# A change to a kernel

A Trainium2 kernel in Tile for eight cores. Each change is traced through the code before it is run; then its result is given, and at the end why.

## The inputs

From the reference program:

~~~python
D_MODEL = 1024
BATCH = 1
SEQ = 256
DEPTH = 2
HG_HEADS = 4
HG_DK = 64
HG_DV = 64
HG_CHUNK = 64
MLA_HEADS = 4
MLA_Q_RANK = 256
MLA_KV_RANK = 128
MLA_NOPE = 64
MLA_ROPE = 32
MLA_V = 64
MLA_QK = MLA_NOPE + MLA_ROPE
ROPE_BASE = 10000.0
CONV_CH = 256
CONV_K = 31
SB_HEADS = 4
SB_HEAD_DIM = 64
N_BRANCH = 4
BRANCH_W = 256
D_FF = 2816
FFN_CONV_K = 3
ATTN_BLOCK = 128
EPS = 1e-6
IN_COLS = (HG_HEADS * HG_DK, HG_HEADS * HG_DK, HG_HEADS * HG_DV, HG_HEADS * HG_DV,
           MLA_Q_RANK, MLA_KV_RANK, MLA_ROPE,
           2 * CONV_CH,
           SB_HEADS * SB_HEAD_DIM, SB_HEADS * SB_HEAD_DIM, SB_HEADS * SB_HEAD_DIM,
           N_BRANCH * D_MODEL)
D_IN = 4 * 256 + 256 + 128 + 32 + 512 + 3 * 256 + 4 * 1024
kernel_name = "hybrid_gated_parallel_mixer_block"
F32 = jnp.float32
_drawn_inputs = setup_float32
def setup_float32(seed: int = 0) -> dict:
    key = jax.random.key(0)
    ks = jax.random.split(key, 24)
    def nrm(k, shape, scale):
        return jax.random.normal(k, shape, F32) * scale
    def gain(k, shape):
        return 1.0 + 0.1 * jax.random.normal(k, shape, F32)
    res_scale = (2.0 * DEPTH) ** -0.5
    L = DEPTH
    return {
        "x": nrm(ks[0], (BATCH, SEQ, D_MODEL), 1.0),
        "g_mix": gain(ks[1], (L, D_MODEL)),
        "w_in": nrm(ks[2], (L, D_MODEL, D_IN), D_MODEL ** -0.5),
        "lb_logits": nrm(ks[3], (L, HG_HEADS * HG_DK), 0.5),
        "g_hg_out": gain(ks[4], (L, HG_DV)),
        "g_q_lat": gain(ks[5], (L, MLA_Q_RANK)),
        "w_uq": nrm(ks[6], (L, MLA_Q_RANK, MLA_HEADS * MLA_QK), MLA_Q_RANK ** -0.5),
        "g_kv_lat": gain(ks[7], (L, MLA_KV_RANK)),
        "w_ukv": nrm(ks[8], (L, MLA_KV_RANK, MLA_HEADS * (MLA_NOPE + MLA_V)), MLA_KV_RANK ** -0.5),
        "g_qk_q": gain(ks[9], (L, MLA_QK)),
        "g_qk_k": gain(ks[10], (L, MLA_QK)),
        "conv_w": nrm(ks[11], (L, CONV_K, CONV_CH), CONV_K ** -0.5),
        "conv_b": nrm(ks[12], (L, CONV_CH), 0.02),
        "conv_ln_g": gain(ks[13], (L, CONV_CH)),
        "conv_ln_b": nrm(ks[14], (L, CONV_CH), 0.02),
        "w_branch": nrm(ks[15], (L, N_BRANCH, BRANCH_W, D_MODEL), BRANCH_W ** -0.5),
        "w_out": nrm(ks[16], (L, D_MODEL, D_MODEL), D_MODEL ** -0.5 * res_scale),
        "g_ffn": gain(ks[17], (L, D_MODEL)),
        "w_up": nrm(ks[18], (L, D_MODEL, 2 * D_FF), D_MODEL ** -0.5),
        "ffn_conv_w": nrm(ks[19], (L, FFN_CONV_K, 2 * D_FF), FFN_CONV_K ** -0.5),
        "ffn_conv_b": nrm(ks[20], (L, 2 * D_FF), 0.02),
        "w_down": nrm(ks[21], (L, D_FF, D_MODEL), D_FF ** -0.5 * res_scale),
    }
def setup_float32(seed=0):
    import zlib
    import numpy as np
    out = dict(_drawn_inputs(seed))
    spreads = {}
    factors = {'lb_logits': 42.143,
     'g_q_lat': 7.816,
     'g_kv_lat': 4.979,
     'g_qk_q': 7.784,
     'g_qk_k': 7.972,
     'conv_b': 5.632,
     'conv_ln_b': 8.0,
     'ffn_conv_b': 5.069}
    for name, (base, spread) in spreads.items():
        noise = np.random.default_rng([zlib.crc32(name.encode()), seed]).standard_normal(out[name].shape)
        drawn = base * np.exp(spread * noise) if base else spread * noise
        out[name] = __import__('jax').numpy.asarray(drawn.astype(out[name].dtype))
    for name, factor in factors.items():
        out[name] = (out[name] * factor).astype(out[name].dtype)
    return out
def setup_inputs():
    return {k: jnp.asarray(v).astype(jnp.bfloat16) for k, v in setup_float32(0).items()}
~~~

## The kernel

This version passes the check below. Parts that the changes do not touch are left out, as marked.

~~~python
import contextlib
import ml_dtypes
import numpy as np
import concourse.bass as bass
import concourse.tile as tile
from concourse import mybir
BF = mybir.dt.bfloat16
F32 = mybir.dt.float32
F16 = mybir.dt.float16
ALU = mybir.AluOpType
ACT = mybir.ActivationFunctionType
AX = mybir.AxisListType
GROUPS = [list(range(8))]
EPS = 1e-6
S = 256
C_HQ, C_HF, C_HV, C_HG, C_CQ, C_CU, C_SQ, C_SK, C_SV, C_GL = 0, 256, 512, 768, 1024, 1440, 1952, 2208, 2464, 2720
FT = (128, 128, 96)
R96 = float(np.sqrt(96.0))
NH = 448 + 448 + 2
def input_shard_spec():
    return {}
def _tables():
# ... lines 23 to 34 left out
    for l in range(1, 8):
        H = 1 << (l - 1)
        low = [x for x in range(128) if (x // H) % 2 == 0]
        a = np.arange(64)
        same = (a[:, None] // H) == (a[None, :] // H)
# ... lines 40 to 46 left out
def kernel(tc, ins, outs):
# ... lines 48 to 52 left out
    SYNC = mybir.DependencyInfo(mybir.DependencyClass.Sync, mybir.DependencyReason.DATA)
    V, T_, Ac, G = nc.vector, nc.tensor, nc.scalar, nc.gpsimd
    MAN = {mybir.EngineType.PE, mybir.EngineType.DVE, mybir.EngineType.Activation, mybir.EngineType.Pool}
    def bc(ap, n, axis=1):
        sh = list(ap.shape)
        return ap.unsqueeze(axis).to_broadcast(sh[:axis] + [n] + sh[axis:])
    flat = lambda ap: ap.rearrange("p a b -> p (a b)")
# ... lines 60 to 65 left out
    ):
        cur = {}
        @contextlib.contextmanager
        def psum(name, a, m, t):
            with tc.psum_pool(name=name, bufs=1) as pool:
                old = dict(cur)
                cur.update(pool=pool, a=a, m=m, t=t)
                yield
                cur.update(old)
        def ps(shape, dt=F32, tag="a"):
            return cur["pool"].tile(shape, dt, tag=tag, bufs=cur[tag], name="ps_" + tag)
        def dep(d, other):
            tc.add_manual_dep(d.ins, other.ins.name, SYNC, reason="load order")
        chain = []
        def ld(out, in_, depth=3, hold=None):
            d = dma(out=out, in_=in_)
            if len(chain) >= depth:
                dep(d, chain[-depth])
            if hold is not None:
                dep(d, hold)
            chain.append(d)
            return d
        sd = nc.scalar.dma_start
        gd = nc.gpsimd.dma_start
        xtm = wk.tile([128, 2, 1024], BF, name="xtm")
        tI = wt.tile([128, 128], F32, name="tI")
        idf = tI[:]
        rowG = wt.tile([8, 128], BF, name="rowG")
        rowA = wt.tile([3, 128], BF, name="rowA")
        rowF = wt.tile([7, 2, 352], BF, name="rowF")
        fbg = wt.tile([1, 2, 352], BF, name="fbg")
        rowC = wt.tile([31, 2, 256], BF, name="rowC")
        rowL = wt.tile([6, 128], BF, name="rowL")
        rowQ = wt.tile([2, 128], BF, name="rowQ")
        rowK = wt.tile([2, 128], BF, name="rowK")
        onesb = wt.tile([128, 256], BF, name="onesb")
# ... lines 102 to 119 left out
        W = [dict(wp=wt.tile([128, 8, 512], BF, name=f"wp{l}")) for l in range(2)]
        def cols(l, c0, off, n, hold=None):
            d = dma(out=W[l]["wp"][:, :, c0:c0 + n], in_=win[l, :, bass.ds(off, n)].rearrange("(k p) c -> p k c", p=128))
            if hold is not None:
                dep(d, hold)
            return d
        def gate_tiles(l):
            w = W[l]
            w["gl"] = wt.tile([128, 8, 4, 128], BF, name=f"wgl{l}", tag="wgl")
            w["br"] = wt.tile([128, 8, 128], BF, name=f"wbr{l}", tag="wbr")
            w["out"] = wt.tile([128, 8, 128], BF, name=f"wout{l}", tag="wout")
        def load_gl(l, hold=None):
            for n in range(4):
                d = dma(out=W[l]["gl"][:, :, n, :], in_=win[l, :, bass.ds(pid * 128 + (C_GL + 1024 * n), 128)].rearrange("(k p) c -> p k c", p=128))
                if hold is not None:
                    dep(d, hold)
        def load_br(l):
            w = W[l]
            ld(w["br"][:], ins["w_branch"][l, :, :, bass.ds(pid * 128, 128)].rearrange("n (k p) c -> p (n k) c", p=128))
            ld(w["out"][:], ins["w_out"][l, :, bass.ds(pid * 128, 128)].rearrange("(k p) c -> p k c", p=128))
        def load_ffn(l):
            w = W[l]
            w["up"] = wt.tile([128, 8, 2, 352], BF, name=f"wup{l}", tag="wup")
            for h in range(2):
                for i in range(2):
                    ld(w["up"][:, 4 * i:4 * i + 4, h, :], ins["w_up"][l, 512 * i:512 * i + 512, bass.ds(pid * 352 + 2816 * h, 352)].rearrange("(k p) c -> p k c", p=128))
            w["dn"] = wt.tile([128, 3, 1024], BF, name=f"wdn{l}", tag="wdn")
            ld(w["dn"][:, 0:2, :], ins["w_down"][l, bass.ds(pid * 352, 256), :].rearrange("(k p) c -> p k c", p=128))
            ld(w["dn"][0:96, 2, :], ins["w_down"][l, bass.ds(pid * 352 + 256, 96), :])
        idb = wt.tile([128, 128], BF, name="idb")
        V.tensor_copy(idb[:], idf)
        onesf = wt.tile([128, 128], F32, name="onesf")
        V.memset(onesf[:], 1.0)
        idh = wt.tile([128, 128], F16, name="idh")
        G.tensor_copy(idh[:], idf)
        id2 = wt.tile([128, 128], F32, name="id2")
        G.tensor_scalar(id2[:], idf, 2.0, None, ALU.mult)
        powc = wt.tile([128, 8], F32, name="powc")
        G.memset(powc[:, 0:6], -0.5)
        G.memset(powc[:, 6:8], 0.5)
        xT = [ex.tile([128, 8, S], BF, name=f"xT{i}") for i in range(2)]
        ub = wt.tile([128, 6, 2 + S], BF, name="ub")
        G.memset(ub[:, :, 0:2], 0.0)
        rb = wt.tile([128, S], F32, name="rb")
        xown = wk.tile([128, 2, 128], BF, name="xown")
        def warm(n):
            pd = ps([128, S], F32, tag="t")
            for _ in range(n):
                T_.matmul(pd[:], onesb[:, 0:128], onesb[:], start=True, stop=True)
        colp = wt.tile([128, 8], F32, name="colp")
        ssx = wk.tile([128, 2], F32, name="ssx")
        junk = wk.tile([128, 1024], BF, name="junk")
        def x_prep():
            warm(10)
            ptc_ = ps([128, 8], BF, tag="t")
            T_.transpose(ptc_[:], rowG[:], idb[0:8, 0:8])
            V.tensor_copy(colp[:], ptc_[:])
            pts = [ps([128, 256], BF, tag=t) for t in "aamm"]
            for k in range(4):
                T_.transpose(pts[k][:, 0:128], xtm[:, 0, 128 * k:128 * k + 128], idb[:])
            for k in range(8):
                if k < 4:
                    pt = pts[k]
                else:
                    pt = ps([128, 256], BF, tag="aamm"[k - 4])
                    T_.transpose(pt[:, 0:128], xtm[:, 0, 128 * k:128 * k + 128], idb[:])
                T_.transpose(pt[:, 128:256], xtm[:, 1, 128 * k:128 * k + 128], idb[:])
                if k % 4 == 1:
                    Ac.activation(xT[0][:, k, :], pt[:], ACT.Copy, scale=colp[:, k:k + 1])
                else:
                    V.tensor_scalar(xT[0][:, k, :], pt[:], colp[:, k:k + 1], None, ALU.mult)
            for j in range(2):
                Ac.activation(junk[:], xtm[:, j, :], ACT.Square, accum_out=ssx[:, j:j + 1])
        def prep_ffn(l):
            w = W[l]
            pt = ps([128, 3, 8], BF, tag="t")
            for m in range(3):
                nc.tensor.transpose(pt[0:FT[m], m, 0:7], rowF[:, l, 128 * m:128 * m + FT[m]], idb[0:7, 0:7])
            fwf = wt.tile([128, 3, 7], F32, name=f"fwf{l}")
            nc.scalar.copy(fwf[:, 0:2, :], pt[:, 0:2, 0:7])
            nc.scalar.copy(fwf[0:96, 2, :], pt[0:96, 2, 0:7])
            w["fwf"] = fwf
        def prep_dg(l, eng):
            w = W[l]
            fwf = w["fwf"]
            dg = wt.tile([128, 3, 6, 128], BF, name=f"dg{l}")
            for m in range(3):
                n = FT[m]
                for i in range(6):
                    eng.tensor_scalar(dg[0:n, m, i, 0:n], idb[0:n, 0:n], fwf[0:n, m, i:i + 1], None, ALU.mult)
            w["dg"] = dg
        def keep_warm(rhs, ident, n):
            pd = ps([128, S], F32, tag="t")
            for _ in range(n):
                nc.tensor.matmul(pd[:], ident, rhs, start=True, stop=True)
        def allgather(dst, src, pattern="R p f -> S p R f", rearr=None):
            with tc.collective(replica_groups=GROUPS, shared_outs=[dst], sems=1) as cc:
                (recv,) = cc.sems
                if rearr:
                    inc = cc.remote_dma_broadcast_einops(dst, src, remote_sem=recv, rearrange=rearr)
                else:
                    inc = cc.remote_dma_broadcast_einops(dst, src, remote_sem=recv, repeat=pattern)
                cc.wait_inc(recv, inc, acquire=[dst])
        def send_x(pn, xold, g, dst, sname):
            gh = wk.tile([128, 1], F32, name="gh", bufs=2)
            nc.gpsimd.tensor_scalar(gh[:], g, 0.5, None, ALU.mult)
            xg = wk.tile([128, S], F32, name="xg", bufs=2)
            nc.gpsimd.tensor_scalar(xg[:], xold[:], g, None, ALU.mult)
            xs = ex.tile([128, S], BF, name="xs_" + sname)
            nc.vector.scalar_tensor_tensor(xs[:], pn[:], gh[:], xg[:], ALU.mult, ALU.add)
            x = wk.tile([128, S], F32, name="x_" + sname)
            nc.vector.scalar_tensor_tensor(x[:], pn[:], 0.5, xold[:], ALU.mult, ALU.add)
            sq = wk.tile([128, S], BF, name="xsq", bufs=2)
# ... lines 233 to 237 left out
            sss = ex.tile([128, 2], F32, name="sss_" + sname)
            nc.vector.tensor_copy(sss[:], pss[:])
            ssa = ex.tile([128, 8, 2], F32, name="ssa_" + sname)
# ... lines 241 to 247 left out
        def stats_a(sst):
            if len(sst.shape) == 3:
                ss = wk.tile([128, 2], F32, name="ss2", bufs=2)
                V.tensor_reduce(ss[:], sst.rearrange("p r f -> p f r"), AX.X, ALU.add)
                sst = ss[:]
            st = wk.tile([128, 2, 2], F32, name="stc", bufs=2)
            V.tensor_scalar(st[:, :, 1], sst, 1.0 / 1024, EPS, ALU.mult, ALU.add)
            i2 = G.tensor_tensor(st[:, :, 0], st[:, :, 1], powc[:, 0:2], ALU.pow)
            dgr = wk.tile([128, 2, 128], F32, name="dgr")
            return st, dgr, i2
        def stats_d(st, dgr):
            for j in range(2):
                V.tensor_scalar(dgr[:, j, :], idf, st[:, j, 0:1], None, ALU.mult)
        def stats_b(dgr):
            prb = ps([128, S], F32, tag="t")
            for j in range(2):
                T_.matmul(prb[:, 128 * j:128 * j + 128], onesf[:], dgr[:, j, :], start=True, stop=True)
            Ac.copy(rb[:], prb[:])
        def bload(name, l2, shape, dt=BF):
            t = wt.tile(shape, dt, name="p_" + name)
            gd(out=t[:], in_=l2)
            return t
        HALF = lambda h: slice(64 * h, 64 * h + 64)
        PER = [dict() for _ in range(4)]
        def cproj(dst, w, c0, X, k_list, first, last):
            for i, k in enumerate(k_list):
                T_.matmul(dst, w[:, k % 8, c0:c0 + 128], X(k), start=(first and i == 0), stop=(last and i == len(k_list) - 1))
        def arm_mla(l, X, sst, ys, gates, hold):
            P_ = PER[0]
# ... lines 277 to 280 left out
            if l == 0:
                P_["ukv"] = wt.tile([128, 2, 256], BF, name="wukv")
                uqx = P_["uq"] = wt.tile([128, 2, 2, 2, 128], BF, name="wuq")
                gkb = wt.tile([128, 2, 32], BF, name="gkb")
                gd(out=gkb[:], in_=ins["g_qk_k"][:, 64:96].partition_broadcast(128))
                P_["csk"] = wt.tile([128, 2, 64], F32, name="t_rope")
                P_["msk"] = wt.tile([128, 128], BF, name="t_mla")
                tq = wt.tile([128, S], F32, name="t_rq")
                dma(out=P_["ukv"][:, 0], in_=ins["w_ukv"][0, :, bass.ds(par * 256, 256)])
                def ld_uq(ll):
                    for m in range(2):
                        dma(out=uqx[:, ll, m, :, 0:96], in_=ins["w_uq"][ll, 128 * m:128 * m + 128, bass.ds(par * 192, 192)].rearrange("p (h c) -> p h c", h=2))
                ld_uq(0)
                dma(out=flat(P_["csk"][:]), in_=tabs[2][:, :])
                dma(out=tq[:], in_=tabs[4][:, :])
                dma(out=P_["msk"][:], in_=tabs[0][:, :])
                load_gl(0)
                dma(out=P_["ukv"][:, 1], in_=ins["w_ukv"][1, :, bass.ds(par * 256, 256)])
                ld_uq(1)
            msk, csk = P_["msk"], P_["csk"][:].rearrange("p j (a f) -> p j a f", a=2)
            v2 = lambda ap: ap.rearrange("p (a b) -> p a b", a=2)
            with tc.manual_schedule(engines=MAN), tc.sbuf_pool(name=f"mla{l}", bufs=1) as wk, psum(f"pmla{l}", 2, 2, 2):
                if l == 0:
                    x_prep()
                st, dgr, _ = stats_a(sst)
                v_ = st[:, :, 1]
                sm = wk.tile([128, 16], F32, name="m_sm")
                V.reciprocal(sm[:, 2:4], v_)
                V.tensor_scalar(sm[:, 12:14], v_, EPS, None, ALU.mult)
                V.tensor_scalar(sm[:, 8:10], v_, 96 * EPS * EPS, None, ALU.mult)
                pkv = ps([128, S], F32, tag="m")
                pkr = ps([128, 2, 32], F32, tag="m")
                pqs_ = [ps([128, S], F32, tag="a") for _ in range(2)]
                last = 15 if l == 0 else 7
                if l == 0:
                    xlo = wk.tile([128, 8, S], BF, name="xlo")
                xf_ = lambda k: X[:, k, :] if k < 8 else xlo[:, k - 8, :]
                def mkv(k):
                    T_.matmul(pkv[:], w[:, k % 8, 256:384], xf_(k), start=(k == 0), stop=(k == last))
                def mkr(k):
                    for j in range(2):
                        T_.matmul(pkr[:, j, :], xf_(k)[:, 128 * j:128 * j + 128], w[:, k % 8, 384:416], start=(k == 0 and j == 0), stop=(k == last and j == 1))
                def mq(m, k):
                    T_.matmul(pqs_[m][:], w[:, k % 8, 128 * m:128 * m + 128], xf_(k), start=(k == 0), stop=(k == last))
                if l == 0:
                    colL = P_["colL"] = wt.tile([128, 6], F32, name="colL")
                    colG = wt.tile([128, 4], F32, name="colG")
# ... lines 328 to 348 left out
                    QT = P_["QT"] = wt.tile([128, 2, S], F32, name="QT")
                    gk = P_["gk"] = wt.tile([128, 2, 2, 2, 32], F32, name="gk")
                    gkr = wt.tile([128, 2, 32], F32, name="gkr")
                    G.tensor_scalar(gkr[:], gkb[:], R96, None, ALU.mult)
                    xs2 = lambda ap: ap.rearrange("p (x f) -> p x f", x=2)
                    for ll in range(2):
# ... lines 355 to 357 left out
                        if ll == 0:
                            sw = lambda l2: [G.tensor_copy(uqx[:, l2, :, :, 96 + 16 * b:112 + 16 * b].rearrange("p m h c -> p (m h) c"), uqx[:, l2, :, :, 80 - 16 * b:96 - 16 * b].rearrange("p m h c -> p (m h) c")) for b in range(2)]
                            sw(0)
                lo = range(8, last + 1) if l == 0 else range(8)
                for k in lo:
# ... lines 363 to 368 left out
                cT = wk.tile([128, 768], BF, name="cT")
                cL = wk.tile([128, 768], BF, name="cL")
                cs = wk.tile([128, 768], BF, name="cs")
                KV = slice(512, 768)
                gkv = colL[:, 4 + l:5 + l]
                kr = wk.tile([128, 2, 32], F32, name="kr")
# ... lines 375 to 378 left out
                krs = wk.tile([128, 2, 32], F32, name="krs")
                G.tensor_tensor(krs[:], kr[:], kr[:], ALU.mult)
                rpk = wk.tile([128, 2, 2, 32], F32, name="rpk")
# ... lines 382 to 384 left out
                kre = wk.tile([128, 2, 32], F32, name="kre")
# ... lines 386 to 401 left out
                M = lambda m: slice(256 * m, 256 * m + 256)
                Ac.activation(cT[:, M(0)], pqs_[0][:], ACT.Copy, scale=gql(0))
                Ac.activation(cs[:, M(0)], pqs_[0][:], ACT.Square)
                dk = wk.tile([128, 6], F32, name="dk")
                rk6 = wk.tile([128, 8], F32, name="rk6")
# ... lines 407 to 410 left out
                kred = wk.tile([128, 2, 2, 32], F32, name="kred")
                zsq = wk.tile([128, 2, 2, 64], F32, name="zsq")
# ... lines 413 to 416 left out
                rk = v2(rk6[:, 0:4])
                V.scalar_tensor_tensor(cL[:, M(0)], pqs_[0][:], gql(0), cT[:, M(0)], ALU.mult, ALU.subtract)
                V.tensor_tensor(kred[:], bc(kre[:], 2, 2), bc(bc(rk6[:, 4:6], 32, 2), 2, 2), ALU.mult)
                Ac.activation(cT[:, M(1)], pqs_[1][:], ACT.Copy, scale=gql(1))
                V.scalar_tensor_tensor(cL[:, M(1)], pqs_[1][:], gql(1), cT[:, M(1)], ALU.mult, ALU.subtract)
                Ac.activation(cs[:, M(1)], pqs_[1][:], ACT.Square)
                if l == 0:
                    for ll in range(2):
                        Ac.activation(QT[0:64, ll, :], tq[0:64, :], ACT.Copy, scale=colG[0:64, 2 + ll:3 + ll])
                        Ac.activation(QT[64:128, ll, :], tq[64:128, :], ACT.Copy, scale=colG[64:128, ll:ll + 1])
                kf = wk.tile([128, 2, 2, 128], F32, name="kf")
                V.tensor_tensor(kf[:, :, :, 0:64], pz4[:, :, :, 0:64], bc(rk, 64, 3), ALU.mult)
                V.tensor_tensor(kf[:, :, :, 64:128], bc(kred[:].rearrange("p j d f -> p j (d f)"), 2, 2), bc(rk, 64, 3), ALU.mult)
                pqz = ps([128, 2, S], F32, tag="m")
# ... lines 431 to 437 left out
                qT = wk.tile([128, 2, S], F32, name="qT")
                qsq = wk.tile([96, 2, S], BF, name="qsq")
                Ac.activation(qsq[:], pqz[0:96], ACT.Square)
                kT = wk.tile([128, 2, S], F32, name="kT")
                ptk = ps([128, 2, 2, 128], F32, tag="a")
# ... lines 443 to 450 left out
                for j in range(2):
                    for h in range(2):
                        T_.matmul(pst[:, 4 + 2 * j + h:5 + 2 * j + h], qsq[:, h, 128 * j:128 * j + 128], onesb[0:96, 0:1], start=True, stop=True)
                V.scalar_tensor_tensor(sm[:, 10:12], pst[:, 2:4], 96 * EPS / 256, sm[:, 8:10], ALU.mult, ALU.add)
                qd = wk.tile([128, 2, 2], F32, name="qd")
                rq = wk.tile([128, 4], F32, name="rq")
                V.tensor_tensor(qd[:], v2(pst[:, 4:8]), bc(sm[:, 10:12], 2, 2), ALU.add)
                G.tensor_tensor(rq[:], flat(qd[:]), powc[:, 0:4], ALU.pow)
                e1 = wk.tile([128, 2], F32, name="e1")
                V.reciprocal(e1[:], rk6[:, 4:6])
                V.tensor_tensor(e1[:], e1[:], st[:, :, 0], ALU.mult)
                vm = wk.tile([128, 2, 2, 64], F16, name="vm")
                for j in range(2):
                    Ac.activation(vm[:, j], pz4[:, j, :, 64:128], ACT.Copy, scale=e1[:, j:j + 1])
                mx = wk.tile([128, 3, 2, 2], F32, name="mx")
                pe = wk.tile([128, 2, 384], F16, name="pe")
                pT = wk.tile([128, 2, 384], F16, name="pT")
                pscs = []
                for h in range(2):
                    psc = ps([128, 384], F32, tag="m" if h else "a")
                    T_.matmul(psc[:, 0:128], idb[:], msk[:], start=True, stop=False)
                    T_.matmul(psc[:, 256:384], idb[:], msk[:], start=False, stop=False)
                    T_.matmul(psc[:, 0:128], qT[:, h, 0:128], kT[:, h, 0:128], start=False, stop=False)
                    T_.matmul(psc[:, 128:256], qT[:, h, 128:256], kT[:, h, 0:128], start=False, stop=False)
                    T_.matmul(psc[:, 256:384], qT[:, h, 128:256], kT[:, h, 128:256], start=False, stop=True)
                    pscs.append(psc)
                SEG = (slice(0, 128), slice(128, 384))
# ... lines 478 to 484 left out
                for h in range(2):
# ... lines 486 to 488 left out
                    ptp[h] = ps([128, 384], F16, tag="t")
                    T_.transpose(ptp[h][:, 0:128], pe[:, h, 0:128], idh[:])
                    T_.transpose(ptp[h][:, 128:256], pe[:, h, 128:256], idh[:])
                    T_.transpose(ptp[h][:, 256:384], pe[:, h, 256:384], idh[:])
                    (V.tensor_copy if h else Ac.copy)(pT[:, h, :], ptp[h][:])
                pom = ps([128, S], F32, tag="a")
                for h in range(2):
                    T_.matmul(pom[HALF(h), :], vm[:, 0, h, :], pT[:, h, 0:256], start=True, stop=False)
                    T_.matmul(pom[HALF(h), 128:256], vm[:, 1, h, :], pT[:, h, 256:384], start=False, stop=True)
                Ac.copy(ys[:], pom[:])
                stats_d(st, dgr)
                stats_b(dgr)
                gates(1)
                if l == 0:
                    sw(1)
        def arm_hgrn(l, X, sst, ys, gates, hold):
            P_ = PER[1]
            w = W[l]["wp"]
            for c_, o_ in enumerate((C_HF, C_HQ, C_HV, C_HG)):
                cols(l, 128 * c_, par * 128 + o_, 128, hold if c_ == 0 else None)
            if l == 0:
                P_["tab"] = wt.tile([128, NH], BF, name="t_hg")
                dma(out=P_["tab"][:], in_=tabs[3][:, :])
                P_["gho"] = wt.tile([128, 2, 64], BF, name="gho")
                sd(out=P_["gho"][:], in_=ins["g_hg_out"][:, :].partition_broadcast(128))
                lbr = P_["lbr"] = wt.tile([2, 128], BF, name="lbr")
                sd(out=lbr[:], in_=ins["lb_logits"][:, bass.ds(par * 128, 128)])
                load_gl(0)
            msk = P_["tab"][:, 0:448].rearrange("p (a b) -> p a b", a=7)
# ... lines 518 to 520 left out
            with tc.manual_schedule(engines=MAN), tc.sbuf_pool(name=f"hgrn{l}", bufs=1) as wk, psum(f"phgrn{l}", 2, 2, 2):
# ... lines 522 to 534 left out
                rh = wk.tile([128, 2], F32, name="rh")
                V.tensor_scalar(rh[:], st[:, :, 0], 0.5, None, ALU.mult)
                th = wk.tile([128, S], F32, name="th")
                V.tensor_tensor(th[:], pf, rb[:], ALU.mult)
                Ac.activation(th[:], th[:], ACT.Tanh, scale=0.5)
                hh = wk.tile([128, S], F32, name="hh")
                V.scalar_tensor_tensor(hh[:], pqh, 0.5, rb[:], ALU.mult, ALU.mult)
                tq = wk.tile([128, S], F32, name="tq")
                Ac.activation(tq[:], hh[:], ACT.Tanh)
                lb = P_.get("lb")
                PB = wk.tile([128, 2, S], F32, name="PB")
                QK = wk.tile([128, 2, S], F32, name="QK")
# ... lines 547 to 554 left out
                vv = wk.tile([128, 2, 128], BF, name="h_vv")
                tg = wk.tile([128, 2, 128], F32, name="tg")
# ... lines 557 to 559 left out
                tot = wk.tile([128, 7, 128], F32, name="tot")
                KQ = wk.tile([128, 8, 2, 128], BF, name="KQ")
                def lu(ap, H):
                    v = ap.rearrange("p (b t h) -> p b t h", t=2, h=H)
                    return v[:, :, 0, :], v[:, :, 1, :]
                def at(ap, off, dims):
                    return bass.AP(tensor=ap.tensor, offset=ap.offset + off, ap=[ap.ap[0]] + dims)
# ... lines 567 to 575 left out
                for lv in range(1, 9):
                    H = 1 << (lv - 1)
# ... lines 578 to 583 left out
                    if lv == 1:
                        vp = wk.tile([128, 2, 7, 64], BF, name="vp")
# ... lines 586 to 591 left out
                        pAs = [ps([128, 7, 64], F32, tag=t_) for t_ in "am"]
# ... lines 593 to 600 left out
                    if lv == 3:
                        sg = wk.tile([128, 2, 128], F32, name="sg")
                        V.scalar_tensor_tensor(sg[:], tg[:], 1.0, ptv[:, :, 128:256], ALU.add, ALU.mult)
                    if lv == 3:
                        qk = wk.tile([128, S], BF, name="qk")
# ... lines 606 to 610 left out
                    if lv == 5:
# ... lines 612 to 614 left out
                        dg4 = wk.tile([128, 2, 2], F32, name="dg4")
                        Ac.copy(dg4[:], pdg[:])
                        dgA = wk.tile([128, 2, 2, 128], BF, name="dgA")
                        for j in range(2):
                            for h in range(2):
                                Ac.activation(dgA[:, j, h, :], idb[:], ACT.Copy, scale=dg4[:, j, h:h + 1])
                am = wk.tile([128, 2, 7, 64], BF, name="am")
                for j in range(2):
                    V.tensor_tensor(am[:, j], pAs[j][:], msk, ALU.mult)
                a8 = wk.tile([128, 2, 128], BF, name="a8")
                for h in range(2):
                    Ac.copy(a8[:, h, :], pA8[h][:])
                sg2 = wk.tile([128, 4, 64], F32, name="sg2")
                rgho = wk.tile([128, 2, 64], F32, name="rgho")
# ... lines 629 to 631 left out
                oT = ps([128, S], F32, tag="a")
# ... lines 633 to 635 left out
                for j in range(2):
                    for lv in range(1, 8):
                        H = 1 << (lv - 1)
# ... lines 639 to 643 left out
                osq = wk.tile([128, S], BF, name="osq")
                Ac.activation(osq[:], oT[:], ACT.Square)
                oS = wk.tile([128, S], F32, name="oS")
# ... lines 647 to 650 left out
                ot = wk.tile([128, 2, 4], F32, name="ot")
                V.tensor_scalar(ot[:, 0, :], flat(poss[:]), 1.0 / 64, EPS, ALU.mult, ALU.add)
                G.tensor_tensor(ot[:, 1, :], ot[:, 0, :], powc[:, 0:4], ALU.pow)
                gs = wk.tile([128, 4, 64], BF, name="gs")
                V.tensor_tensor(gs[:], sg2[:], bc(ot[:, 1, :], 64, 2), ALU.mult)
                pgT = ps([128, S], BF, tag="t")
                for j in range(2):
                    T_.transpose(pgT[:, 128 * j:128 * j + 128], gs[:, 2 * j:2 * j + 2, :].rearrange("p h v -> p (h v)"), idb[:])
                V.tensor_tensor(ys[:], oS[:], pgT[:], ALU.mult)
                if l == 0:
                    gates(1)
                if l == 0:
                    ptl = ps([128, 2], BF, tag="t")
                    T_.transpose(ptl[:], P_["lbr"][:], idb[0:2, 0:2])
                    lb = wt.tile([128, 6], F32, name="lb")
                    V.tensor_copy(lb[:, 0:2], ptl[:])
                    V.tensor_tensor(lb[:, 2:3], lb[:, 1:2], lb[:, 0:1], ALU.subtract)
                    Ac.activation(lb[:, 3:4], lb[:, 2:3], ACT.Tanh, scale=0.5)
                    V.tensor_scalar(lb[:, 4:5], lb[:, 3:4], 0.25, 0.75, ALU.mult, ALU.add)
                    V.tensor_scalar(lb[:, 5:6], lb[:, 3:4], -0.25, 0.25, ALU.mult, ALU.add)
                    P_["lb"] = lb
        def arm_sb(l, X, sst, ys, gates, hold):
            P_ = PER[2]
            w = W[l]["wp"]
            for c_, o_ in enumerate((C_SK, C_SQ, C_SV)):
                cols(l, 128 * c_, par * 128 + o_, 128, hold if c_ == 0 else None)
            if l == 0:
                P_["tab"] = wt.tile([128, 384], BF, name="t_sb")
                dma(out=P_["tab"][:], in_=tabs[1][:, :])
                load_gl(0)
                P_["zer"] = wt.tile([128, S], BF, name="zer")
                G.memset(P_["zer"][:], 0.0)
            tab, zer = P_["tab"], P_["zer"]
            SEG = (slice(0, 128), slice(128, 384))
            with tc.manual_schedule(engines=MAN), tc.sbuf_pool(name=f"sb{l}", bufs=1) as wk, psum(f"psb{l}", 2, 2, 2):
# ... lines 686 to 693 left out
                skT = wk.tile([128, S], BF, name="skT")
                V.tensor_tensor(skT[:], pkq[:, 0, :], rb[:], ALU.mult)
                sqT = wk.tile([128, S], BF, name="sqT")
                Ac.copy(sqT[:], pkq[:, 1, :])
                r16 = wk.tile([128, 2], F32, name="r16")
                V.tensor_scalar(r16[:], st[:, :, 0], 0.0625, None, ALU.mult)
                tz = wk.tile([128, 2, 384], F32, name="tz")
                bm = wk.tile([128, 2, 384], F32, name="bm")
                um = wk.tile([128, 2, 384], F32, name="um")
                Pw = wk.tile([128, 2, 386], F32, name="Pw")
                ww = wk.tile([128, 2, 384], BF, name="ww")
                wT = wk.tile([128, 2, 384], BF, name="wT")
                vv = wk.tile([128, 2, 128], BF, name="s_vv")
# ... lines 707 to 740 left out
        def arm_conv(l, X, sst, ys, gates, hold):
            P_ = PER[3]
# ... lines 743 to 747 left out
            if l == 0:
                P_["cb"] = wt.tile([1, 2, 256], BF, name="cb")
                sd(out=P_["cb"][:], in_=ins["conv_b"][:, :].unsqueeze(0))
                lnb = wt.tile([128, 2, 2, 256], BF, name="lnb")
# ... lines 752 to 754 left out
                P_["u"] = wt.tile([128, 2, 192], BF, name="u")
                G.memset(P_["u"][:], 0.0)
                P_["cw0"] = wt.tile([128, 2, 31], F32, name="cw0")
            u = P_["u"]
            with tc.manual_schedule(engines=MAN), tc.sbuf_pool(name=f"conv{l}", bufs=1) as wk, psum(f"pconv{l}", 2, 2, 2):
# ... lines 760 to 782 left out
                rbw = wk.tile([128, 160], F32, name="rbw")
                V.tensor_scalar(rbw[:], rb[:, bass.ds(par * 96, 160)], 0.5, None, ALU.mult)
                cg = wk.tile([128, 2, 160], F32, name="cg")
                ca = wk.tile([128, 2, 160], F32, name="ca")
# ... lines 787 to 802 left out
                if l == 0:
                    cln = wt.tile([128, 2, 2, 256], F32, name="cln")
# ... lines 805 to 808 left out
                cv = wk.tile([128, 2, 128], F32, name="cv")
# ... lines 810 to 815 left out
                bs = wk.tile([128, 6], F32, name="bs")
                V.bn_stats(bs[:], pcf)
                mv = wk.tile([128, 4], F32, name="mv")
# ... lines 819 to 821 left out
                xn = wk.tile([128, 256], F32, name="xn")
                V.scalar_tensor_tensor(xn[:], pcf, mv[:, 0:1], cln[:, 0, l, :], ALU.subtract, ALU.mult)
                V.scalar_tensor_tensor(xn[:], xn[:], mv[:, 3:4], cln[:, 1, l, :], ALU.mult, ALU.add)
                tn = wk.tile([128, 256], F32, name="tn")
                Ac.activation(tn[:], xn[:], ACT.Tanh)
                yc = wk.tile([128, 256], BF, name="yc")
# ... lines 828 to 838 left out
        cdg = [wt.tile([128, 2, 31, 128], BF, name=f"cdg{i}") for i in range(2)]
        cw1 = wt.tile([128, 2, 31], F32, name="cw1")
        def build_taps(ll, cw, lo, hi, eng):
            for e in range(lo, hi):
                m, tap = e // 31, e % 31
                sc, o_ = cw[:, m, tap:tap + 1], cdg[ll][:, m, tap, :]
                if eng is Ac:
                    Ac.activation(o_, idb[:], ACT.Copy, scale=sc)
                else:
                    eng.tensor_scalar(o_, idb[:], sc, None, ALU.mult)
        sst = ssx[:]
        xr = None
        hold = None
        for l in range(2):
            w = W[l]
            X = xT[0]
            ys = ex.tile([128, S], F16, name="ys", bufs=1)
            pool_g, pool_b = contextlib.ExitStack(), contextlib.ExitStack()
            pool_g.enter_context(psum(f"pg{l}", 2, 0, 0))
            pgs = [ps([128, 2, S], F32) for _ in range(2)]
            def gate_mm(n2):
                for n in range(2):
                    for k in range(8):
                        T_.matmul(pgs[n2][:, n, :], w["gl"][:, k, 2 * n2 + n, :], X[:, k, :], start=(k == 0), stop=(k == 7))
            args = (l, X, sst, ys, gate_mm, hold)
            gate_tiles(l)
            if l == 1:
                load_gl(1, hold)
                load_br(1)
            with tc.If(kind < 2) as c0:
                with tc.If(kind == 0) as c1:
                    arm_mla(*args)
                with c1.Else():
                    arm_hgrn(*args)
            with c0.Else():
                with tc.If(kind == 3) as c2:
                    arm_conv(*args)
                with c2.Else():
                    arm_sb(*args)
            if l == 0:
                load_br(0)
                ld(xown[:], ins["x"][0, :, bass.ds(pid * 128, 128)].rearrange("(j p) d -> p j d", p=128))
            load_ffn(l)
            pool_b.enter_context(psum(f"pb{l}", 2, 2, 2))
            man = contextlib.ExitStack()
            man.enter_context(tc.manual_schedule(engines={mybir.EngineType.PE, mybir.EngineType.DVE, mybir.EngineType.Activation}))
            warm(10)
            ye = ex.tile([128, 8, S], F16, name="ye", bufs=1)
            allgather(ye[:], ys[:])
            tgl = wk.tile([128, 4, S], F32, name="tgl")
            def gate_out(n2):
                tg_ = tgl[:, 2 * n2:2 * n2 + 2, :]
                V.tensor_tensor(tg_, pgs[n2][:], bc(rb[:], 2), ALU.mult)
                Ac.activation(tg_, tg_, ACT.Tanh, scale=0.5)
            gate_out(0)
            gate_out(1)
            pm_ = ps([128, S], F32, tag="t")
            mg = wk.tile([128, 4, S], F16, name="mg")
            for n2 in range(2):
                pb = ps([128, 2, S], F32, tag="m")
                for n in range(2):
                    br = 2 * n2 + n
                    for kt in range(2):
                        rhs = ye[:, 6:8, 128 * kt:128 * kt + 128] if br == 2 else ye[:, (2, 0, None, 4)[br] + kt, :]
                        T_.matmul(pb[:, n, :], w["br"][:, 2 * br + kt, :], rhs, start=(kt == 0), stop=(kt == 1))
                    V.scalar_tensor_tensor(mg[:, br, :], tgl[:, br, :], 1.0, pb[:, n, :], ALU.add, ALU.mult)
                    T_.matmul(pm_[:], idh[:], mg[:, br, :], start=(br == 0), stop=(br == 3))
            ms = ex.tile([128, S], F16, name="ms", bufs=1)
            Ac.copy(ms[:], pm_[:])
            keep_warm(ms[:], idh[:], 10)
            if l == 0:
                xr = wk.tile([128, S], F32, name="xr")
                pt = ps([128, 256], BF, tag="t")
                for j in range(2):
                    T_.transpose(pt[:, 128 * j:128 * j + 128], xown[:, j, :], idb[:])
                Ac.copy(xr[:], pt[:])
                colc = wt.tile([128, 3], F32, name="colc")
                ptc_ = ps([128, 3], BF, tag="t")
                T_.transpose(ptc_[:], rowA[:], idb[0:3, 0:3])
                V.tensor_copy(colc[:], ptc_[:])
                prep_ffn(0)
# ... lines 920 to 925 left out
            me = ex.tile([128, 8, S], F16, name="me", bufs=1)
# ... lines 927 to 942 left out
            hid = wk.tile([128, 3, S], BF, name="hid")
            fwf = w["fwf"]
            ai = ex.tile([128, 8, S], BF, name="ai", bufs=1)
# ... lines 946 to 956 left out
            def conv(m):
# ... lines 958 to 964 left out
                tf = wk.tile([128, S], F32, name="tf", bufs=2)
                nc.scalar.activation(tf[0:n], pcv[0:n, 1, :], ACT.Tanh, scale=0.5)
                sf = wk.tile([128, S], F32, name="sf", bufs=2)
# ... lines 968 to 972 left out
            def down(m):
                n = FT[m]
                for d in range(8):
                    nc.tensor.matmul(pds[d // 2][:, d % 2, :], w["dn"][0:n, m, 128 * d:128 * d + 128], hid[0:n, m, :], start=(m == 0 and d % 2 == 0), stop=(m == 2 and d % 2 == 1))
# ... lines 977 to 983 left out
            ao = ex.tile([128, 8, S], BF, name="ao", tag="ye", bufs=1)
# ... lines 985 to 993 left out
            else:
                xt = ex.tile([128, 2, 128], BF, name="xt")
# ... lines 996 to 1001 left out
                xe = ex.tile([128, 2, 1024], BF, name="xe", tag="me", bufs=1)
# ... lines 1003 to 1007 left out
~~~

## The check

Each version is built for the chip and then run in the instruction-level simulator with its race detector on. The run must end, and the outputs must be finite and agree with the reference within bounds. A version can fail by a data race, a semaphore race, a deadlock, NaN or inf, wrong values, a read of memory that it has not written, or a refusal by the build. The simulator fills memory that was never written with NaN and refuses most reads of bytes that still belong to an earlier tile. Tile gives a tile its slot at its first write; tiles of one tag take their slots in the order in which the code first writes them, while other ready work may be reordered; a deadlock over slots is found when the kernel is built.

## Change 1, to the kernel above

~~~diff
--- before.py
+++ after.py
@@ -133,9 +133,9 @@
                 d = dma(out=W[l]["gl"][:, :, n, :], in_=win[l, :, bass.ds(pid * 128 + (C_GL + 1024 * n), 128)].rearrange("(k p) c -> p k c", p=128))
                 if hold is not None:
                     dep(d, hold)
-        def load_br(l):
+        def load_br(l, hold=None):
             w = W[l]
-            ld(w["br"][:], ins["w_branch"][l, :, :, bass.ds(pid * 128, 128)].rearrange("n (k p) c -> p (n k) c", p=128))
+            ld(w["br"][:], ins["w_branch"][l, :, :, bass.ds(pid * 128, 128)].rearrange("n (k p) c -> p (n k) c", p=128), hold=hold)
             ld(w["out"][:], ins["w_out"][l, :, bass.ds(pid * 128, 128)].rearrange("(k p) c -> p k c", p=128))
         def load_ffn(l):
             w = W[l]
@@ -169,27 +169,28 @@
         colp = wt.tile([128, 8], F32, name="colp")
         ssx = wk.tile([128, 2], F32, name="ssx")
         junk = wk.tile([128, 1024], BF, name="junk")
+        tdum = wk.tile([128, 1], F32, name="tdum")
+        Ac.activation(tdum[:], onesf[:, 0:1], ACT.Tanh)
+        xps = []
+        def x_first():
+            xps.extend(ps([128, 4, 256], BF) for _ in range(2))
+            for k in range(8):
+                T_.transpose(xps[k // 4][:, k % 4, 0:128], xtm[:, 0, 128 * k:128 * k + 128], idb[:])
+            for j in range(2):
+                Ac.activation(junk[:], xtm[:, j, :], ACT.Square, accum_out=ssx[:, j:j + 1])
         def x_prep():
-            warm(10)
+            for k in range(8):
+                pt = xps[k // 4][:, k % 4, :]
+                T_.transpose(pt[:, 128:256], xtm[:, 1, 128 * k:128 * k + 128], idb[:])
+                if k == 6:
+                    Ac.activation(xT[0][:, k, :], pt[:], ACT.Copy, scale=colp[:, k:k + 1])
+                else:
+                    V.tensor_scalar(xT[0][:, k, :], pt[:], colp[:, k:k + 1], None, ALU.mult)
+        with psum("p0", 2, 2, 2):
+            warm(5)
             ptc_ = ps([128, 8], BF, tag="t")
             T_.transpose(ptc_[:], rowG[:], idb[0:8, 0:8])
             V.tensor_copy(colp[:], ptc_[:])
-            pts = [ps([128, 256], BF, tag=t) for t in "aamm"]
-            for k in range(4):
-                T_.transpose(pts[k][:, 0:128], xtm[:, 0, 128 * k:128 * k + 128], idb[:])
-            for k in range(8):
-                if k < 4:
-                    pt = pts[k]
-                else:
-                    pt = ps([128, 256], BF, tag="aamm"[k - 4])
-                    T_.transpose(pt[:, 0:128], xtm[:, 0, 128 * k:128 * k + 128], idb[:])
-                T_.transpose(pt[:, 128:256], xtm[:, 1, 128 * k:128 * k + 128], idb[:])
-                if k % 4 == 1:
-                    Ac.activation(xT[0][:, k, :], pt[:], ACT.Copy, scale=colp[:, k:k + 1])
-                else:
-                    V.tensor_scalar(xT[0][:, k, :], pt[:], colp[:, k:k + 1], None, ALU.mult)
-            for j in range(2):
-                Ac.activation(junk[:], xtm[:, j, :], ACT.Square, accum_out=ssx[:, j:j + 1])
         def prep_ffn(l):
             w = W[l]
             pt = ps([128, 3, 8], BF, tag="t")
@@ -302,12 +303,8 @@
             with tc.manual_schedule(engines=MAN), tc.sbuf_pool(name=f"mla{l}", bufs=1) as wk, psum(f"pmla{l}", 2, 2, 2):
                 if l == 0:
                     x_prep()
-                st, dgr, _ = stats_a(sst)
-                v_ = st[:, :, 1]
-                sm = wk.tile([128, 16], F32, name="m_sm")
-                V.reciprocal(sm[:, 2:4], v_)
-                V.tensor_scalar(sm[:, 12:14], v_, EPS, None, ALU.mult)
-                V.tensor_scalar(sm[:, 8:10], v_, 96 * EPS * EPS, None, ALU.mult)
+                if l == 1:
+                    st, dgr, _ = stats_a(sst)
                 pkv = ps([128, S], F32, tag="m")
                 pkr = ps([128, 2, 32], F32, tag="m")
                 pqs_ = [ps([128, S], F32, tag="a") for _ in range(2)]
@@ -358,6 +355,13 @@
                         if ll == 0:
                             sw = lambda l2: [G.tensor_copy(uqx[:, l2, :, :, 96 + 16 * b:112 + 16 * b].rearrange("p m h c -> p (m h) c"), uqx[:, l2, :, :, 80 - 16 * b:96 - 16 * b].rearrange("p m h c -> p (m h) c")) for b in range(2)]
                             sw(0)
+                if l == 0:
+                    st, dgr, _ = stats_a(sst)
+                v_ = st[:, :, 1]
+                sm = wk.tile([128, 16], F32, name="m_sm")
+                V.reciprocal(sm[:, 2:4], v_)
+                V.tensor_scalar(sm[:, 12:14], v_, EPS, None, ALU.mult)
+                V.tensor_scalar(sm[:, 8:10], v_, 96 * EPS * EPS, None, ALU.mult)
                 lo = range(8, last + 1) if l == 0 else range(8)
                 for k in lo:
                     mkv(k)
@@ -427,6 +431,7 @@
                 kf = wk.tile([128, 2, 2, 128], F32, name="kf")
                 V.tensor_tensor(kf[:, :, :, 0:64], pz4[:, :, :, 0:64], bc(rk, 64, 3), ALU.mult)
                 V.tensor_tensor(kf[:, :, :, 64:128], bc(kred[:].rearrange("p j d f -> p j (d f)"), 2, 2), bc(rk, 64, 3), ALU.mult)
+                stats_d(st, dgr)
                 pqz = ps([128, 2, S], F32, tag="m")
                 for h in range(2):
                     for m in range(2):
@@ -462,6 +467,9 @@
                 vm = wk.tile([128, 2, 2, 64], F16, name="vm")
                 for j in range(2):
                     Ac.activation(vm[:, j], pz4[:, j, :, 64:128], ACT.Copy, scale=e1[:, j:j + 1])
+                if l == 0:
+                    sw(1)
+                stats_b(dgr)
                 mx = wk.tile([128, 3, 2, 2], F32, name="mx")
                 pe = wk.tile([128, 2, 384], F16, name="pe")
                 pT = wk.tile([128, 2, 384], F16, name="pT")
@@ -496,11 +504,7 @@
                     T_.matmul(pom[HALF(h), :], vm[:, 0, h, :], pT[:, h, 0:256], start=True, stop=False)
                     T_.matmul(pom[HALF(h), 128:256], vm[:, 1, h, :], pT[:, h, 256:384], start=False, stop=True)
                 Ac.copy(ys[:], pom[:])
-                stats_d(st, dgr)
-                stats_b(dgr)
                 gates(1)
-                if l == 0:
-                    sw(1)
         def arm_hgrn(l, X, sst, ys, gates, hold):
             P_ = PER[1]
             w = W[l]["wp"]
@@ -629,36 +633,6 @@
                 for j in range(2):
                     G.tensor_scalar(rgho[:, j, :], P_["gho"][:, l, :], rh[:, j:j + 1], None, ALU.mult)
                 G.tensor_tensor(sg2[:].rearrange("p (j h) v -> p j h v", j=2), sg[:].rearrange("p j (h v) -> p j h v", h=2), bc(rgho[:], 2, 2), ALU.mult)
-                oT = ps([128, S], F32, tag="a")
-                for h in range(2):
-                    for j in range(2):
-                        T_.matmul(oT[HALF(h), 128 * j:128 * j + 128], vv[:, j, HALF(h)], dgA[:, j, h, :], start=(j == 0), stop=False)
-                for j in range(2):
-                    for lv in range(1, 8):
-                        H = 1 << (lv - 1)
-                        for h in range(2):
-                            o_ = lu(oT[HALF(h), 128 * j:128 * j + 128], H)[1]
-                            T_.matmul(o_, vp[HALF(h), j, lv - 1, :], am[HALF(h), j, lv - 1, :], start=False, stop=False)
-                for h in range(2):
-                    T_.matmul(oT[HALF(h), 128:256], vv[:, 0, HALF(h)], a8[:, h, :], start=False, stop=True)
-                osq = wk.tile([128, S], BF, name="osq")
-                Ac.activation(osq[:], oT[:], ACT.Square)
-                oS = wk.tile([128, S], F32, name="oS")
-                V.tensor_copy(oS[:], oT[:])
-                poss = ps([128, 2, 2], F32, tag="t")
-                for j in range(2):
-                    T_.matmul(poss[:, j, :], osq[:, 128 * j:128 * j + 128], hmask, start=True, stop=True)
-                ot = wk.tile([128, 2, 4], F32, name="ot")
-                V.tensor_scalar(ot[:, 0, :], flat(poss[:]), 1.0 / 64, EPS, ALU.mult, ALU.add)
-                G.tensor_tensor(ot[:, 1, :], ot[:, 0, :], powc[:, 0:4], ALU.pow)
-                gs = wk.tile([128, 4, 64], BF, name="gs")
-                V.tensor_tensor(gs[:], sg2[:], bc(ot[:, 1, :], 64, 2), ALU.mult)
-                pgT = ps([128, S], BF, tag="t")
-                for j in range(2):
-                    T_.transpose(pgT[:, 128 * j:128 * j + 128], gs[:, 2 * j:2 * j + 2, :].rearrange("p h v -> p (h v)"), idb[:])
-                V.tensor_tensor(ys[:], oS[:], pgT[:], ALU.mult)
-                if l == 0:
-                    gates(1)
                 if l == 0:
                     ptl = ps([128, 2], BF, tag="t")
                     T_.transpose(ptl[:], P_["lbr"][:], idb[0:2, 0:2])
@@ -669,6 +643,36 @@
                     V.tensor_scalar(lb[:, 4:5], lb[:, 3:4], 0.25, 0.75, ALU.mult, ALU.add)
                     V.tensor_scalar(lb[:, 5:6], lb[:, 3:4], -0.25, 0.25, ALU.mult, ALU.add)
                     P_["lb"] = lb
+                oT = ps([128, S], F32, tag="a")
+                for h in range(2):
+                    for j in range(2):
+                        T_.matmul(oT[HALF(h), 128 * j:128 * j + 128], vv[:, j, HALF(h)], dgA[:, j, h, :], start=(j == 0), stop=False)
+                for j in range(2):
+                    for lv in range(1, 8):
+                        H = 1 << (lv - 1)
+                        for h in range(2):
+                            o_ = lu(oT[HALF(h), 128 * j:128 * j + 128], H)[1]
+                            T_.matmul(o_, vp[HALF(h), j, lv - 1, :], am[HALF(h), j, lv - 1, :], start=False, stop=False)
+                for h in range(2):
+                    T_.matmul(oT[HALF(h), 128:256], vv[:, 0, HALF(h)], a8[:, h, :], start=False, stop=True)
+                osq = wk.tile([128, S], BF, name="osq")
+                Ac.activation(osq[:], oT[:], ACT.Square)
+                oS = wk.tile([128, S], F32, name="oS")
+                V.tensor_copy(oS[:], oT[:])
+                poss = ps([128, 2, 2], F32, tag="t")
+                for j in range(2):
+                    T_.matmul(poss[:, j, :], osq[:, 128 * j:128 * j + 128], hmask, start=True, stop=True)
+                ot = wk.tile([128, 2, 4], F32, name="ot")
+                V.tensor_scalar(ot[:, 0, :], flat(poss[:]), 1.0 / 64, EPS, ALU.mult, ALU.add)
+                G.tensor_tensor(ot[:, 1, :], ot[:, 0, :], powc[:, 0:4], ALU.pow)
+                gs = wk.tile([128, 4, 64], BF, name="gs")
+                V.tensor_tensor(gs[:], sg2[:], bc(ot[:, 1, :], 64, 2), ALU.mult)
+                pgT = ps([128, S], BF, tag="t")
+                for j in range(2):
+                    T_.transpose(pgT[:, 128 * j:128 * j + 128], gs[:, 2 * j:2 * j + 2, :].rearrange("p h v -> p (h v)"), idb[:])
+                V.tensor_tensor(ys[:], oS[:], pgT[:], ALU.mult)
+                if l == 0:
+                    gates(1)
         def arm_sb(l, X, sst, ys, gates, hold):
             P_ = PER[2]
             w = W[l]["wp"]
@@ -855,6 +859,9 @@
             ys = ex.tile([128, S], F16, name="ys", bufs=1)
             pool_g, pool_b = contextlib.ExitStack(), contextlib.ExitStack()
             pool_g.enter_context(psum(f"pg{l}", 2, 0, 0))
+            if l == 0:
+                with tc.manual_schedule(engines=MAN):
+                    x_first()
             pgs = [ps([128, 2, S], F32) for _ in range(2)]
             def gate_mm(n2):
                 for n in range(2):
@@ -864,7 +871,7 @@
             gate_tiles(l)
             if l == 1:
                 load_gl(1, hold)
-                load_br(1)
+                here = Ac.copy(ssc[:], flat(sst))
             with tc.If(kind < 2) as c0:
                 with tc.If(kind == 0) as c1:
                     arm_mla(*args)
@@ -877,7 +884,10 @@
                     arm_sb(*args)
             if l == 0:
                 load_br(0)
+                ssc = wk.tile([128, 16], F32, name="ssc")
                 ld(xown[:], ins["x"][0, :, bass.ds(pid * 128, 128)].rearrange("(j p) d -> p j d", p=128))
+            else:
+                load_br(1, here)
             load_ffn(l)
             pool_b.enter_context(psum(f"pb{l}", 2, 2, 2))
             man = contextlib.ExitStack()
@@ -894,15 +904,14 @@
             gate_out(1)
             pm_ = ps([128, S], F32, tag="t")
             mg = wk.tile([128, 4, S], F16, name="mg")
-            for n2 in range(2):
-                pb = ps([128, 2, S], F32, tag="m")
-                for n in range(2):
-                    br = 2 * n2 + n
-                    for kt in range(2):
-                        rhs = ye[:, 6:8, 128 * kt:128 * kt + 128] if br == 2 else ye[:, (2, 0, None, 4)[br] + kt, :]
-                        T_.matmul(pb[:, n, :], w["br"][:, 2 * br + kt, :], rhs, start=(kt == 0), stop=(kt == 1))
-                    V.scalar_tensor_tensor(mg[:, br, :], tgl[:, br, :], 1.0, pb[:, n, :], ALU.add, ALU.mult)
-                    T_.matmul(pm_[:], idh[:], mg[:, br, :], start=(br == 0), stop=(br == 3))
+            pbs = [ps([128, 2, S], F32, tag="m") for _ in range(2)]
+            for br in range(4):
+                for kt in range(2):
+                    rhs = ye[:, 6:8, 128 * kt:128 * kt + 128] if br == 2 else ye[:, (2, 0, None, 4)[br] + kt, :]
+                    T_.matmul(pbs[br // 2][:, br % 2, :], w["br"][:, 2 * br + kt, :], rhs, start=(kt == 0), stop=(kt == 1))
+            for br in range(4):
+                V.scalar_tensor_tensor(mg[:, br, :], tgl[:, br, :], 1.0, pbs[br // 2][:, br % 2, :], ALU.add, ALU.mult)
+                T_.matmul(pm_[:], idh[:], mg[:, br, :], start=(br == 0), stop=(br == 3))
             ms = ex.tile([128, S], F16, name="ms", bufs=1)
             Ac.copy(ms[:], pm_[:])
             keep_warm(ms[:], idh[:], 10)
~~~

### Trace

1. Hunks in order.
   - `load_br` gains `hold`, passed to the `w["br"]` load.
   - `tdum`, a Tanh, `xps`, `x_first` and a new `x_prep` appear. `xps` is two `[128, 4, 256]` BF PSUM tiles, default tag "a". A pool `p0` (2, 2, 2) holds `warm(5)` and the `colp` transpose.
   - `arm_mla`: `stats_a` and the `sm` lines move down for l = 0; `stats_d`, `stats_b` (PSUM tag "t") and `sw(1)` move up.
   - `arm_hgrn`: the `lb` block (PSUM `ptl`, tag "t") moves in front of `oT`.
   - Main loop: `x_first()` runs inside pool `pg0`, before `pgs`. `here = Ac.copy(ssc[:], flat(sst))` is added, and `load_br(1, here)` moves behind the arms.
   - The branch merge uses two "m" tiles `pbs` and two loops.

2. `tdum`: its input is `onesf`, set by `V.memset(onesf[:], 1.0)` above it. A `[128, 1]` F32 SBUF output is legal for ScalarE. The growth is a few bytes, so no space sum is needed.

3. Pool `p0`: `with psum("p0", 2, 2, 2)` takes 6 banks and closes before `pg0` opens. `warm(5)` reads `onesb`, allocated above. `ptc_` is read by `V.tensor_copy(colp[:], ptc_[:])` inside the same block. `colp` is then read by `x_prep` under its own name. Nothing remains open here.

4. Shapes in `x_first`: 4 x 256 x 2 bytes = 2048, one bank per tile. k = 0 writes `xps[0][:, 0, 0:128]`, k = 3 writes `xps[0][:, 3, 0:128]`, k = 7 writes `xps[1][:, 3, 0:128]`. Each run is 128 elements, even and starting at a multiple of 512 bytes, so it meets the Trainium skill's PSUM condition for 2-byte transposes: unit step, and each pair an aligned word. A transpose clears the bank's written bits but overwrites and does not touch other bytes, so earlier halves survive.

5. `x_prep` writes `pt[:, 128:256]` for k = 1 while VectorE may be reading k = 0 in the same bank. Is that a PSUM collision? Same-tile, same-bank accesses by two engines are tracked and serialised by Tile. The order is T(0), V(0), T(1), V(1), with no backward wait. The ScalarE read at k = 6 is bank 1 and is tracked likewise. Closed.

6. Slots of pool `pg0`: `psum(f"pg{l}", 2, 0, 0)` gives tag "a" two slots. First writes for l = 0 are `xps[0]`, then `xps[1]`, in `x_first`. Both slots are now taken. `pgs = [ps([128, 2, S], F32) for _ in range(2)]` is 2 x 256 x 4 = 2048 bytes each, the same tag in the same pool. So `pgs[0]` and `pgs[1]` can get a slot only when `xps[0]` and `xps[1]` are released. No other bank is available: pg (2) plus an arm's 2 + 2 + 2 is all 8.

7. Where are `pgs` first written? Only in `gate_mm`: `T_.matmul(pgs[n2][:, n, :], ...)`. `gate_mm` is handed to the arms as `gates`; the printed calls are `gates(1)` at the end of `arm_mla`, and `gates(1)` in `arm_hgrn` for l = 0. The first write in program order is therefore inside `arm_mla`, inside `tc.If(kind == 0)`.

8. Where are `xps` last read? In `x_prep`, called in `arm_mla` under `if l == 0`. A core of another kind must also fill `xT[0]`, which `X = xT[0]` feeds to its projections, and `x_prep` is the only printed writer of it. The three other calls would lie in the partly omitted heads of `arm_hgrn`, `arm_sb` and `arm_conv`; those lines are not visible. If they exist, `xps` has readers, and second-half writers, in all four exclusive arms.

9. Can `xps` be released before `gates(...)` in `arm_mla`? A release depends on all accessors of the tile. In emission order these are: `x_first`, `x_prep` in `arm_mla`, `gates` in `arm_mla`, then `x_prep` in `arm_hgrn`, `arm_conv`, `arm_sb`. The first write of `pgs` in the first arm needs a slot whose release waits for accessors in later blocks. Those blocks come after the first arm in emission order, and an `If` with its Else is scheduled as one unit: its instructions cannot be interleaved with those outside.

10. Could exclusive arms save it, since only one runs on a given core? The build emits all arms and assigns one slot to `pgs`, a tile shared by all arms and read after them by `gate_out`. At its first write in arm 0, `xps` still has pending uses in the other arms. Even seen as a single unit, the outer If both reads `xps` and first writes `pgs`, so the slot needed inside the unit becomes free only after it.

11. Did the earlier code have this shape? There `x_prep` made its transposed tiles with `ps` inside each arm's own pool, so every arm held and freed its own tiles. `pgs` was alone in `pg0`, with two free slots. The change creates the first tiles in view that are written before the If, used inside several arms, and superseded inside an arm.

12. `ssc`: created in the l = 0 pass after the arms and first written in l = 1 by `here`. At l = 1 `sst` has to be three-dimensional for `flat`; `ssa` is `[128, 8, 2]`, 16 elements, matching `[128, 16]`, though the assignment itself is left out. `load_br(1, here)` adds a wait from a DMA on an earlier ScalarE copy, so no cycle arises there.

13. `arm_mla` moves: `sm` now follows the l = 0 preparation; its printed users (`sm[:, 8:10]`, `sm[:, 10:12]`) come later. `stats_d` writes `dgr` after `stats_a` filled `st`. `stats_b` takes a "t" bank after the `vm` copies, and its only reader is `Ac.copy(rb[:], prb[:])`, queued right behind. `ptp` takes "t" afterwards and `rb` is read in `gate_out`. `sw(1)` reads `uqx`, loaded by `ld_uq(1)`, which Tile orders.

14. `arm_hgrn`: the `lb` block reads `P_["lbr"]`, loaded at the arm's start. `ptl` is read out at once by `V.tensor_copy`, so `poss` and `pgT` get "t" slots later.

15. `pbs`: two "m" tiles for two "m" slots, each a full bank. In one bank, group n = 0 ends before n = 1 starts with `start=True`, which clears only bits; the finished data stay. `pm_` accumulates alone in its bank over br = 0..3. Sound.

16. Weighing: every hunk but one closes. The one left is the sharing of `pg0`'s two "a" slots by `xps` and `pgs`, with uses of `xps` expected in four arms and the first write of `pgs` in the first. On the release rule this is a wait on something that comes later, independent of timing, and it is met while the kernel is built. The uncertainty is the omitted `x_prep` calls and how the builder places releases around `If`. The forecast is a slot deadlock at build.

Verdict before the run: it deadlocks (chance of passing: 27 in 100).

### Result

The version deadlocked.

~~~text
concourse.bass_interp.DeadlockException: Deadlock detected!
Tile ps_a_231 (needed by I-455, InstMatmult from kernel.py::869) is waiting for a slot of tag 'a' of pool 'pg0' (bufs=2); all of that tag's slots are held by ps_a_218, ps_a_219.
If the tiles on a line above must be live at the same time, raise bufs= for their tag or give some of them another tag.
Core 0, ins I-456, InstMatmult from kernel.py::869 deadlocked waiting for instruction I-455, InstMatmult from kernel.py::869 to start in instruction I-456
Core 0, ins I-457, InstMatmult from kernel.py::869 deadlocked waiting for instruction I-456, InstMatmult from kernel.py::869 to start in instruction I-457
Core 0, ins I-464, InstMatmult from kernel.py::869 deadlocked waiting for instruction I-463, InstMatmult from kernels/tile_own_4
~~~

## Trying a fix

Steps 6 to 10 found this: ps_a_231, first written by I-455 in gate_mm, is a pgs tile. ps_a_218 and ps_a_219 are the two xps tiles holding pg0's bufs=2. The repair must end every use of xps before the If.

~~~diff
--- before.py
+++ after.py
@@ -172,19 +172,20 @@
         tdum = wk.tile([128, 1], F32, name="tdum")
         Ac.activation(tdum[:], onesf[:, 0:1], ACT.Tanh)
-        xps = []
         def x_first():
-            xps.extend(ps([128, 4, 256], BF) for _ in range(2))
+            xps = [ps([128, 4, 128], BF) for _ in range(2)]
             for k in range(8):
-                T_.transpose(xps[k // 4][:, k % 4, 0:128], xtm[:, 0, 128 * k:128 * k + 128], idb[:])
+                T_.transpose(xps[k // 4][:, k % 4, :], xtm[:, 0, 128 * k:128 * k + 128], idb[:])
+            for k in range(8):
+                V.tensor_scalar(xT[0][:, k, 0:128], xps[k // 4][:, k % 4, :], colp[:, k:k + 1], None, ALU.mult)
             for j in range(2):
                 Ac.activation(junk[:], xtm[:, j, :], ACT.Square, accum_out=ssx[:, j:j + 1])
         def x_prep():
             for k in range(8):
-                pt = xps[k // 4][:, k % 4, :]
-                T_.transpose(pt[:, 128:256], xtm[:, 1, 128 * k:128 * k + 128], idb[:])
+                pt = ps([128, 128], BF, tag="aamm"[k % 4])
+                T_.transpose(pt[:], xtm[:, 1, 128 * k:128 * k + 128], idb[:])
                 if k == 6:
-                    Ac.activation(xT[0][:, k, :], pt[:], ACT.Copy, scale=colp[:, k:k + 1])
+                    Ac.activation(xT[0][:, k, 128:256], pt[:], ACT.Copy, scale=colp[:, k:k + 1])
                 else:
-                    V.tensor_scalar(xT[0][:, k, :], pt[:], colp[:, k:k + 1], None, ALU.mult)
+                    V.tensor_scalar(xT[0][:, k, 128:256], pt[:], colp[:, k:k + 1], None, ALU.mult)
         with psum("p0", 2, 2, 2):
             warm(5)
~~~

The xps tiles have their last readers in x_first, so both pg0 slots free before any arm writes pgs. The second halves take each arm's own "a" and "m" slots, as before the change, and each is read out directly; no bank is added. Together the halves fill xT[0]. The remaining risk is a fault in the moved or left-out lines that the deadlock hid, such as slots of tag "t". Chance of passing: 84 in 100.

The patched version passed the check.

The pass confirms that reading `xps` out in `x_first` frees the slots. The rest of the change passes the check together with that repair; no hunk was tested alone, and the patched version was not run on a chip. That both halves of `xT[0]` are filled in the other three arms rests on left-out `x_prep` calls. The patch cures the fault and keeps the early transposes, but needs 16 reads into `xT[0]` instead of 8. "The repair must end every use of xps before the If" is too strong: `pgs` itself could hold the first halves as F32 products with `idb`, which was not tried.

## Why change 1 failed

The rule is in the check's text: a tile takes its slot at its first write. When all slots of its tag are taken, it finds one only after a tile that holds one has been released, and a release comes after all accessors of that tile. Before the change `pgs` was alone in `pg0`, and `x_prep` drew its tiles from the arm's own pool, so neither held a slot that the other needed.

On a chip. The build stops while the instructions are being ordered, so no program exists and nothing reaches a chip.

The trace in hindsight. The forecast of the trace was right. Step 6 decided it, counting two slots for `xps` and `pgs`; steps 7 to 10 placed the first write of `pgs` inside an arm, before the release.

Step 3 is false at "takes 6 banks": only `warm` and `ptc_` allocate in `p0`, both with tag "t", so at most two slots are used. The conclusion about `p0` does not depend on it. Step 9 is false where it lists `gates` among the accessors of `xps`: `gate_mm` writes only `pgs`. The wait on the uses of `xps` in later arms does not depend on that entry.

Steps 8 to 11 rested on left-out `x_prep` calls in the other three arms; the message and the pass of the patched version fit them without printing them. Step 7 could not see any earlier `gates(0)` calls, which do not alter the cause. The patched version kept the other hunks and passed, which agrees with the steps that closed them, 12 to 15 among them.

To carry over. When a change adds tiles to a pool whose tag has too few slots for them and its existing tiles together, and the new tiles are written before an `If` and used in its arms, check whether the old tiles are first written inside an arm. If so, read the new tiles out before the `If`, let one tile serve both uses, or, where banks are free, raise the tag's `bufs` or use another tag.
